# A change to a kernel

A Trainium2 kernel in raw Bass for eight cores. Each change is traced through the code before it is run; then its result is given, and at the end why.

## The inputs

From the reference program:

~~~python
D_MODEL = 1024
BATCH = 8
SEQ = 2048
DEPTH = 1
MEM_LEN = 256
HG_HEADS = 4
HG_DIM = 128
HG_WIDTH = HG_HEADS * HG_DIM
HG_CHUNK = 64
DA_HEADS = 4
DA_QK_DIM = 64
DA_V_DIM = 2 * DA_QK_DIM
DA_QK_WIDTH = DA_HEADS * 2 * DA_QK_DIM
DA_WIDTH = DA_HEADS * DA_V_DIM
ROPE_DIM = DA_QK_DIM // 4
ROPE_THETA = 500000.0
Q_BLOCK = 128
MIX_WIDTH = HG_WIDTH + DA_WIDTH
XA_HEADS = 4
XA_DIM = D_MODEL // XA_HEADS
N_EXPERTS = 16
EC_FACTOR = 2
D_FF_EXPERT = 2 * D_MODEL
LN_EPS = 1e-5
RMS_EPS = 1e-6
DEEPNORM_ALPHA = (2.0 * DEPTH) ** 0.25
DEEPNORM_BETA = (8.0 * DEPTH) ** -0.25
IN_SIZES = (HG_WIDTH, HG_WIDTH, HG_WIDTH, HG_WIDTH, HG_WIDTH, DA_QK_WIDTH, DA_QK_WIDTH, DA_WIDTH)
IN_COLS = sum(IN_SIZES)
IN_OFFSETS = tuple(sum(IN_SIZES[:i + 1]) for i in range(len(IN_SIZES) - 1))
def setup_inputs(seed: int = 0) -> dict:
    key = jax.random.key(seed)
    ks = jax.random.split(key, 32)
    f32 = jnp.float32
    nrm = lambda k, shape, scale: jax.random.normal(k, shape, f32) * scale
    gain = lambda k, shape: 1.0 + 0.02 * jax.random.normal(k, shape, f32)
    return {
        'x': nrm(ks[0], (BATCH, SEQ, D_MODEL), 1.0),
        'mem': nrm(ks[1], (BATCH, MEM_LEN, D_MODEL), 1.0),
        'emb_ln_g': gain(ks[2], (D_MODEL,)),
        'emb_ln_b': nrm(ks[3], (D_MODEL,), 0.02),
        'w_in': nrm(ks[4], (DEPTH, D_MODEL, IN_COLS), D_MODEL ** -0.5),
        'hg_lb_logits': nrm(ks[5], (2, DEPTH + 1, HG_WIDTH), 0.1),
        'hg_norm_g': gain(ks[6], (DEPTH, HG_WIDTH)),
        'da_lambda_q1': nrm(ks[7], (DEPTH, DA_QK_DIM), 0.1),
        'da_lambda_k1': nrm(ks[8], (DEPTH, DA_QK_DIM), 0.1),
        'da_lambda_q2': nrm(ks[9], (DEPTH, DA_QK_DIM), 0.1),
        'da_lambda_k2': nrm(ks[10], (DEPTH, DA_QK_DIM), 0.1),
        'da_subln_g': gain(ks[11], (DEPTH, DA_V_DIM)),
        'w_mix_out': nrm(ks[12], (DEPTH, MIX_WIDTH, D_MODEL), MIX_WIDTH ** -0.5 * DEEPNORM_BETA),
        'ln1_g': gain(ks[13], (DEPTH, D_MODEL)),
        'ln1_b': nrm(ks[14], (DEPTH, D_MODEL), 0.02),
        'xa_wq': nrm(ks[15], (DEPTH, D_MODEL, D_MODEL), D_MODEL ** -0.5),
        'xa_wk': nrm(ks[16], (DEPTH, D_MODEL, D_MODEL), D_MODEL ** -0.5),
        'xa_wv': nrm(ks[17], (DEPTH, D_MODEL, D_MODEL), D_MODEL ** -0.5),
        'xa_wo': nrm(ks[18], (DEPTH, D_MODEL, D_MODEL), D_MODEL ** -0.5 * DEEPNORM_BETA),
        'ln2_g': gain(ks[19], (DEPTH, D_MODEL)),
        'ln2_b': nrm(ks[20], (DEPTH, D_MODEL), 0.02),
        'w_router': nrm(ks[21], (DEPTH, D_MODEL, N_EXPERTS), D_MODEL ** -0.5),
        'w_gate': nrm(ks[22], (DEPTH, N_EXPERTS, D_MODEL, D_FF_EXPERT), D_MODEL ** -0.5),
        'w_up': nrm(ks[23], (DEPTH, N_EXPERTS, D_MODEL, D_FF_EXPERT), D_MODEL ** -0.5),
        'w_down': nrm(ks[24], (DEPTH, N_EXPERTS, D_FF_EXPERT, D_MODEL), D_FF_EXPERT ** -0.5 * DEEPNORM_BETA),
        'ln3_g': gain(ks[25], (DEPTH, D_MODEL)),
        'ln3_b': nrm(ks[26], (DEPTH, D_MODEL), 0.02),
    }
~~~

## The kernel

This version passes the check below. Parts that the changes do not touch are left out, as marked.

~~~python
import contextlib
import math
import numpy as np
import concourse.bass as bass
import concourse.mybir as mybir
from concourse.bass_utils import run_bass_kernel_spmd
F32 = mybir.dt.float32
F32R = mybir.dt.float32r
U32 = mybir.dt.uint32
AF = mybir.ActivationFunctionType
ALU = mybir.AluOpType
AX = mybir.AxisListType
T = 2048
# ... lines 14 to 20 left out
def build():
    nc = bass.Bass("TRN2", target_bir_lowering=False)
    def din(name, shape):
# ... lines 24 to 29 stand in the diff
    w_dv_d = din("w_dv", [128, 4096])
    w_mix_d = din("w_mix", [D, D])
    wq_d = din("xa_wq", [D, D])
    wk_d = din("xa_wk", [D, D])
    wv_d = din("xa_wv", [D, D])
    wo_d = din("xa_wo", [D, D])
    wr_d = din("w_router", [D, 16])
# ... lines 37 to 58 left out
    with st:
        def sem(name):
            return st.enter_context(nc.semaphore(name))
        def at(name, off, shape, dt=F32):
            return nc.alloc_sbuf_tensor_at(name, list(shape), dt, offset=16512 + off)
        RA = at("RA", 0, [128, 16384], F32R)
        RB = at("RB", 65536, [128, 16384], F32R)
# ... lines 66 to 72 left out
        cols = at("cols", 210496, [128, 64])
# ... lines 74 to 76 left out
        ctok = at("ctok", 211136, [128, 16])
        zsel_t = at("zsel", 211200, [128, 320], F32R)
        ropeC_t = at("ropeC", 131072, [128, 2048])
        ropeS_t = at("ropeS", 131072 + 8192, [128, 2048])
        rotk_t = at("rotk", 180224, [128, 2048], F32R)
        qkw_t = at("qkw", 180224 + 8192, [128, 2048], F32R)
        zacc_t = at("zacc", 180224 + 16384, [128, 1024])
# ... lines 84 to 90 stand in the diff
        oneh_t = at("oneh", 65536 + 4 * 12288, [128, 2048])
        sgt_t = at("sgt", 65536 + 4 * 14336, [128, 512])
        psum = st.enter_context(nc.psum_tensor("psum", [128, 4096], F32))
        ps = [psum[:, 512 * i:512 * (i + 1)] for i in range(8)]
        ident, aI, onesR = ident_t[:, :], aI_t[:, :], onesR_t[:, :]
        def Rb(off, n):
            return SR[:, off:off + n]
        def Fb(off, n):
            return FA[:, off:off + n]
        def ps4(b):
            return ps[b].rearrange("p (a c) -> p a c", c=128)
# ... lines 102 to 104 left out
        hT = RA[:, :].rearrange("p (j t) -> p j t", t=T)
        catT = RB[:, :].rearrange("p (j t) -> p j t", t=T)
# ... lines 107 to 123 left out
        def ln_stats_dve(dve, lo, hi, s_v, v0, s_a, a0):
# ... lines 125 to 129 left out
            dve.tensor_scalar(rstd, var, LN_EPS, None, ALU.add).then_inc(s_v, 1)
            dve.wait_ge(s_a, a0 + 2)
            dve.scalar_tensor_tensor(nmr, mean, -1.0, rstd, ALU.mult, ALU.mult).then_inc(s_v, 1)
        def ln_affine_dve(dve, xb, dst, s_v, v0, s_a, a0):
            dve.wait_ge(s_a, a0 + 4)
            dve.tensor_tensor(xb, xb, gB, ALU.mult).then_inc(s_v, 1)
# ... lines 136 to 211 left out
        def prm_dve(dve):
# ... lines 213 to 215 left out
            dve.tensor_copy(cols[:, 48:64], ps[0][:, 0:16]).then_inc(s_prv, 1)
            dve.wait_ge(s_prv, 1)
            dve.tensor_tensor(c_lb, psl[:, :, 1, :], psl[:, :, 0, :], ALU.subtract).then_inc(s_prv, 1)
            dve.wait_ge(s_pra, 1)
            dve.tensor_scalar(cols[:, 0:8], cols[:, 0:8], 1.0, None, ALU.add).then_inc(s_prv, 1)
            dve.wait_ge(s_prv, 3)
            dve.reciprocal(cols[:, 0:8], cols[:, 0:8]).then_inc(s_prv, 1)
            dve.wait_ge(s_prv, 4)
            dve.tensor_scalar(cols[:, 8:16], cols[:, 0:8], -1.0, 1.0, ALU.mult, ALU.add).then_inc(s_prv, 1)
            dve.wait_ge(s_prv, 5)
            dve.tensor_scalar(cols[:, 40:48], cols[:, 8:16], 0.5, None, ALU.mult).then_inc(s_prv, 1)
            dve.wait_ge(s_prv, 6)
            dve.tensor_tensor(cols[:, 24:32], cols[:, 0:8], cols[:, 40:48], ALU.add).then_inc(s_prv, 1)
            dve.wait_ge(s_prp, 3)
            dve.tensor_scalar(cols[:, 16:20], ps[1][:, 0:4], math.sqrt(128.0), None, ALU.mult).then_inc(s_prv, 1)
            dve.tensor_scalar(cols[:, 20:21], ps[2][:, 0:1], math.sqrt(128.0) * (1.0 - LAMBDA_INIT), None, ALU.mult).then_inc(s_prv, 1)
            dve.wait_ge(s_prm, 112)
            dve.tensor_tensor(lmb[:, 0, :], lmb[:, 0, :], lmb[:, 1, :], ALU.mult).then_inc(s_prv, 1)
            dve.tensor_tensor(lmb[:, 2, :], lmb[:, 2, :], lmb[:, 3, :], ALU.mult).then_inc(s_prv, 1)
            dve.wait_ge(s_prv, 11)
            dve.reduce_sum(cols[:, 22:23], lmb[:, 0, :], axis=AX.X).then_inc(s_prv, 1)
            dve.reduce_sum(cols[:, 23:24], lmb[:, 2, :], axis=AX.X).then_inc(s_prv, 1)
            dve.wait_ge(s_pra, 2)
            dve.tensor_tensor(cols[:, 21:22], cols[:, 23:24], cols[:, 22:23], ALU.subtract).then_inc(s_prv, 1)
            dve.wait_ge(s_prv, 14)
            dve.tensor_scalar(cols[:, 21:22], cols[:, 21:22], -LAMBDA_INIT, None, ALU.add).then_inc(s_prv, 1)
        def prm_act(act):
            act.wait_ge(s_prv, 2)
            act.activation(cols[:, 0:8], cols[:, 0:8], AF.Exp).then_inc(s_pra, 1)
            act.wait_ge(s_prv, 13)
            act.activation(cols[:, 22:24], cols[:, 22:24], AF.Exp).then_inc(s_pra, 1)
        def projB(pe, w, tb, bank):
# ... lines 248 to 254 stand in the diff
        wrot = [Rb(4096 + i * 1024, 1024).rearrange("p (j c) -> p j c", c=128) for i in range(4)]
        wdv = Rb(8192, 4096).rearrange("p (j c) -> p j c", c=512)
        VTM = RB[:, 0:8192].rearrange("p (a c) -> p a c", c=512)
        rot = [RB[:, 14336:16384], rotk_t[:, :]]
# ... lines 259 to 262 left out
        oa, ob = oab[:, 0:512], oab[:, 512:1024]
        zinv, osq = zr[:, 0:512], zr[:, 512:1024]
        ones_lo, ones_hi, mean64 = zsel_t[:, 0:128], zsel_t[:, 64:192], zsel_t[:, 192:320]
        epsc = cols[:, 22:23]
# ... lines 267 to 274 left out
        s_dsq, s_dss = sem("da_squared"), sem("da_square_sum")
        s_dna, s_dnv = sem("da_norm_scalar"), sem("da_norm_vector")
        def da_prefetch_pool(pool):
            pool.dma_start(out=zsel_t[:, :], in_=c_zsel).then_inc(s_zsel, 16)
            for i in range(4):
                pool.dma_start(out=Rb(4096 + i * 1024, 1024), in_=w_rot_d[i]).then_inc(s_rotw, 16)
            pool.dma_start(out=Rb(8192, 4096), in_=w_dv_d).then_inc(s_dvw, 16)
        def qk_w_pool(pool, i):
            if i >= 2:
# ... lines 284 to 299 stand in the diff
                for w in range(2):
                    sp.wait_ge(s_pjs, 8 * hh + 4 * w + 4)
# ... lines 302 to 304 left out
        def proj_pe(pe, hh, b, js):
            i = 2 * hh + b // 4
            bank = 6 if hh else b % 2
# ... lines 308 to 318 left out
        def scores_pe(pe, n):
            g, kc = divmod(n, 16)
            hh, qb = divmod(g, 4)
# ... lines 322 to 330 left out
        def av_pe(pe, n):
            g, kc = divmod(n, 16)
# ... lines 333 to 345 left out
            if kc == 15:
                pe.wait_ge(s_dz, (DZ - 1) * (g + 1))
# ... lines 348 to 350 left out
        def zinv_pe(pe, g, c):
            if c == 0:
                pe.wait_ge(s_dna, 4 * g + 2)
            else:
                pe.wait_ge(s_dnv, 4 * g + 1)
            r = slice(64 * c, 64 * c + 64)
            pe.matmul(ps[7], mean64[r, :], zinv[r, :], start=True, stop=True).then_inc(s_drb, 1)
        def square_sum_pe(pe, g):
            pe.wait_ge(s_dsq, g + 1)
            pe.matmul(ps[7], onesR, osq, start=True, stop=True).then_inc(s_dss, 1)
        def da_pe(pe):
            pe.wait_ge(s_rotw, 64)
            for r in range(8):
# ... lines 364 to 366 left out
                for x in range(2):
                    projB(pe, wrot[2 * w + x], tb, 2 * (r % 2) + x).then_inc(s_rpj, 1)
# ... lines 369 to 383 left out
            for n in range(256):
                g, kc = divmod(n, 16)
# ... lines 386 to 389 left out
                if hh < 3 and b < 8 and p < 6:
                    proj_pe(pe, hh + 1, b, ((0, 1), (2, 3), (4,), (5,), (6,), (7,))[p])
# ... lines 392 to 398 stand in the diff
            square_sum_pe(pe, 15)
        def proj_act(act, hh, b):
            act.wait_ge(s_pj, 8 * hh + b + 1)
            act.copy(qkT[hh % 2][b // 4][:, (b % 4) * 512:(b % 4 + 1) * 512], ps[6 if hh else b % 2]).then_inc(s_pjs, 1)
        def zinv_act(act, g):
            act.wait_ge(s_zp, g + 1)
# ... lines 405 to 410 stand in the diff
            act.wait_ge(s_dna, 4 * g + 3)
            act.activation(ob, ps[7], AF.Exp, scale=-0.5).then_inc(s_dna, 1)
        def da_act(act):
            for tc in range(0, 16, 2):
                act.wait_ge(s_vpj, tc + 1)
                act.copy(VTM[:, tc, :], ps[4 + tc % 4]).then_inc(s_vsa, 1)
# ... lines 417 to 419 left out
            for n in range(256):
                g, kc = divmod(n, 16)
                hh, l = divmod(n, 64)
                act.wait_ge(s_ds, n + 1)
                if n >= 4:
                    g4, k4 = divmod(n - 4, 16)
                    act.wait_ge(s_dav, n - 3)
                    act.wait_ge(s_dz, (DZ - 1) * g4 + min(max(k4, 1), DZ - 1))
                act.activation(E3[n % 4], psum[:, 1024 * (n % 2):1024 * (n % 2) + 1024], AF.Exp, scale=0.125).then_inc(s_de, 1)
                b, p = divmod(l, NP)
                if hh < 3 and b < 8 and p == 6:
# ... lines 431 to 439 stand in the diff
            cs = slice(tb * 512, (tb + 1) * 512)
            dst, bank = rot[w][:, cs], 2 * (r % 2)
            dve.wait_ge(s_rpj, 2 * r + 2)
            dve.tensor_tensor(rtmp[r % 2], ps[bank + 1], ropeS[:, cs], ALU.mult).then_inc(s_rope, 1)
            dve.tensor_tensor(dst, ps[bank], ropeC[:, cs], ALU.mult).then_inc(s_rope, 1)
            dve.wait_ge(s_rope, 3 * r + 2)
            dve.tensor_tensor(dst, dst.bitcast(F32), rtmp[r % 2], ALU.add).then_inc(s_rope, 1)
        def z_dve(dve, n):
            g, kc = divmod(n, 16)
            e = E3[n % 4].bitcast(F32)
            dve.wait_ge(s_de, n + 1)
            if kc > 1:
                dve.wait_ge(s_dz, (DZ - 1) * g + kc - 1)
# ... lines 453 to 455 left out
            dve.tensor_tensor(zr if kc == DZ - 1 else zacc, before, e, ALU.add).then_inc(s_dz, 1)
        def out_dve(dve, g):
            hh, qb = divmod(g, 4)
            dve.wait_ge(s_dna, 4 * g + 4)
            dve.scalar_tensor_tensor(catT[:, 4 + hh, qb * 512:(qb + 1) * 512], oa, cols[:, 20:21], ob, ALU.mult, ALU.mult).then_inc(s_dnv, 1)
        def evict_dve(dve, g):
            dve.wait_ge(s_dav, 16 * (g + 1))
            if g:
                dve.wait_ge(s_dnv, 4 * g)
            dve.tensor_copy(oab, psum[:, 2048:3072]).then_inc(s_dev, 1)
        def first_dve(dve, g):
            dve.wait_ge(s_drb, 2 * g + 1)
            dve.wait_ge(s_dev, g + 1)
            dve.tensor_tensor(oa, oa, ps[7], ALU.mult).then_inc(s_dnv, 1)
        def second_dve(dve, g):
            dve.wait_ge(s_drb, 2 * g + 2)
            dve.scalar_tensor_tensor(ob, ob, cols[:, 21:22], ps[7], ALU.mult, ALU.mult).then_inc(s_dnv, 1)
            dve.wait_ge(s_dnv, 4 * g + 2)
            dve.tensor_tensor(oa, oa, ob, ALU.add).then_inc(s_dnv, 1)
        def da_dve(dve):
# ... lines 476 to 482 left out
            for n in range(256):
                g, kc = divmod(n, 16)
                if g and kc == 0:
                    evict_dve(dve, g - 1)
                if 1 <= kc < DZ:
                    z_dve(dve, n)
                if g and kc == 4:
# ... lines 490 to 496 stand in the diff
            second_dve(dve, 15)
            out_dve(dve, 15)
        NB = 32
        def hb(k):
            u, i = divmod(k, 4)
# ... lines 502 to 567 stand in the diff
            return sum(1 for n in range(k) if hb(n)[1])
        def hg_sp(sp):
# ... lines 570 to 597 stand in the diff
            if k:
                pe.wait_ge(s_ko, k)
            for a in range(4):
                ins = pe.transpose(ps4(2)[:, a, :], k_in[p][:, a * 128:(a + 1) * 128].bitcast(F32), ident)
            ins.then_inc(s_tr, 1)
        def scores_hg_pe(pe, k):
            di = hb(k)[1]
            p = k % 2
            pe.wait_ge(s_qi, k + 1)
            if di:
                pe.wait_ge(s_kf, adds_before(k + 1))
            if k:
                pe.wait_ge(s_mk, k)
            for a in range(4):
                e = slice(64, 128) if di else slice(0, 64)
                o = slice(0, 64) if di else slice(64, 128)
                kk, qq = k_in[p][:, a * 128:(a + 1) * 128], q_in[k % 3][:, a * 128:(a + 1) * 128]
                pe.matmul(ps4(3)[:, a, o], kk, qq[:, o], start=True, stop=True)
                if di:
                    ins = pe.matmul(ps4(3)[:, a, e], k_first[:, a, :], qq[:, e], start=True, stop=True)
                else:
                    ins = pe.matmul(ps4(3)[e, a, e], kk[:, e], qq[:, e], start=True, stop=True)
            ins.then_inc(s_at, 1)
# ... lines 621 to 628 stand in the diff
                a = 3 - m if di else m
                ins = pe.matmul(ps4(5 + k % 2)[:, m, :], koTM[:, a, :], vh[hh][:, 4 * tb + a, :], start=True, stop=True)
            ins.then_inc(s_dd, 1)
        def out_hg_pe(pe, k):
            hh, di, i, tb = hb(k)
            p = k % 2
            pe.wait_ge(s_mk, k + 1)
            if k and hb(k - 1)[1]:
# ... lines 637 to 697 stand in the diff
            if k >= 2:
                act.wait_ge(s_ou, k - 1)
# ... lines 700 to 713 stand in the diff
                act.wait_ge(s_dd, k)
            act.copy(koTM, ps4(2)).then_inc(s_ko, 1)
        def out_hg_act(act, k):
            hh, di, i, tb = hb(k)
# ... lines 718 to 797 stand in the diff
            dve.wait_ge(s_dd, k + 1)
            dve.wait_ge(s_ex, 3 * k + 2)
            if k:
                dve.wait_ge(s_sr, nsr(k))
            for m in range(4):
                pair = ps4(5 + p)[:, m, :]
                if i == 0 and m == 0:
# ... lines 805 to 813 stand in the diff
                dve.wait_ge(s_ou, k - 1)
            tri = tri2[hb(k)[1]]
            dve.tensor_tensor(att[k % 2], ps4(3), tri[:, None, :].broadcast_to([128, 4, 128]), ALU.mult).then_inc(s_mk, 1)
        def out_hg_dve(dve, k):
            hh, di, i, tb = hb(k)
            if di:
                dst = tbs(catT[:, hh, :], tb)
# ... lines 821 to 864 stand in the diff
            for q in range(4):
# ... lines 866 to 889 left out
        def pl_act(act, s_m, s_p, s_a, s_v):
            for tc in range(16):
# ... lines 892 to 896 left out
                act.copy(hT[:, 0:4, tc * 128:(tc + 1) * 128], ps4(4 + p0)).then_inc(s_a, 1)
# ... lines 898 to 1435 left out
        with nc.Block() as block:
            @block.tensor
            def _(pe):
# ... lines 1439 to 1456 left out
            def _(act):
# ... lines 1458 to 1476 left out
            def _(dve):
# ... lines 1478 to 1496 left out
            def _(pool):
# ... lines 1498 to 1514 left out
            def _(sp):
# ... lines 1516 to 1534 left out
def _consts():
# ... lines 1536 to 1543 left out
    c["c_ones"] = np.ones((128, 128), np.float32)
    c["c_triu"] = np.triu(np.ones((128, 128), np.float32))
    c["c_tril"] = np.tril(np.ones((128, 128), np.float32))
    rm = np.ones((128, 512), np.float32)
    rm[:, [0, 64, 192, 320, 448]] = 0.0
    c["c_rmask"] = rm
    inv = 1.0 / (500000.0 ** (np.arange(0, 16, 2, dtype=np.float32) / 16.0))
    ang = np.arange(T, dtype=np.float32)[None, :] * inv[:, None]
    C = np.tile(np.concatenate([np.cos(ang), np.cos(ang)]), (8, 1)).astype(np.float32)
# ... lines 1553 to 1558 left out
def _part(w):
    return np.ascontiguousarray(w.reshape(8, 128, -1).transpose(1, 0, 2)).reshape(128, -1)
# ... lines 1561 to 1569 left out
def _hg_cols(w_in):
    return np.stack([_part(w_in[:, base + h * 128:base + (h + 1) * 128]) for base in range(0, 2560, 512) for h in range(4)])
# ... lines 1572 to 1575 left out
_NC_CACHE = {}
def _prep_inputs(inp):
# ... lines 1578 to 1584 stand in the diff
        "w_router": f(inp["w_router"])[0],
        "w_gate_up": np.concatenate([_ffn_layout(f(inp["w_gate"])[0]), _ffn_layout(f(inp["w_up"])[0])], axis=3),
# ... lines 1587 to 1605 left out
~~~

## The check

Each version is built for the chip and then run in the instruction-level simulator with its race detector on. The run must end, and the outputs must be finite and agree with the reference within bounds. A version can fail by a data race, a semaphore race, a deadlock, NaN or inf, wrong values, a read of memory that it has not written, or a refusal by the build. The simulator fills memory that was never written with NaN and refuses most reads of bytes that still belong to an earlier tile.

## Change 1, to the kernel above

~~~diff
--- before.py
+++ after.py
@@ -24,6 +24,7 @@
         return nc.dram_tensor(name, list(shape), F32, kind="ExternalInput").ap()
     x_d = din("x", [T, D])
     mem_d = din("mem", [256, D])
+    w_v_d = din("w_v", [128, 4096])
     w_hg_d = din("w_hg", [20, 128, 1024])
     w_rot_d = din("w_rot", [4, 128, 1024])
     w_qk_d = din("w_qk", [8, 128, 1024])
@@ -84,7 +85,7 @@
         oab_t = at("oab", 180224 + 20480, [128, 1024])
         zr_t = at("zr", 180224 + 24576, [128, 1024], F32R)
         hgx_t = at("hgx", 180224, [128, 7168])
-        hgn_t = at("hgn", 131072 + 4 * 10240, [128, 1536])
+        hgn_t = at("hgn", 131072 + 4 * 10752, [128, 1536])
         rmask_t = at("rmask", 180224 + 4 * 2688, [128, 384], F32R)
         acc_t = at("acc", 0, [128, 16384])
         xst_t = at("xst", 65536 + 4 * 10240, [128, 2048])
@@ -248,7 +249,7 @@
             for j in range(8):
                 ins = pe.matmul(ps[bank], w[:, j, :], hT[:, j, tb * 512:(tb + 1) * 512], start=j == 0, stop=j == 7)
             return ins
-        DZ = 10
+        DZ = 13
         NP = 7
         qkT = [[Rb(b * 4096 + w * 2048, 2048) for w in range(2)] for b in range(2)]
         E3 = [Rb(8192 + i * 1024, 1024) for i in range(4)]
@@ -284,16 +285,8 @@
                 pool.wait_ge(s_pj, 4 * (i - 1))
             pool.dma_start(out=qkw_t[:, (i % 2) * 1024:(i % 2 + 1) * 1024], in_=w_qk_d[i]).then_inc(s_qkw[i % 2], 16)
         def da_pool(pool):
-            for i in range(4):
+            for i in range(8):
                 qk_w_pool(pool, i)
-            for hh in range(4):
-                for qb in range(4):
-                    da_square_pool(pool, 4 * hh + qb)
-                    if qb % 2 == 0 and hh < 2:
-                        qk_w_pool(pool, 2 * hh + 4 + qb // 2)
-        def da_square_pool(pool, g):
-            pool.wait_ge(s_dnv, 4 * g + 3)
-            pool.tensor_tensor(osq, oa, oa, ALU.mult).then_inc(s_dsq, 1)
         def da_sp(sp):
             sp.wait_ge(s_rope, 24)
             for hh in range(4):
@@ -392,7 +385,7 @@
                 av_pe(pe, n)
                 if g and kc in (4, 6):
                     zinv_pe(pe, g - 1, (kc - 4) // 2)
-                if g and kc == 8:
+                if g and kc == 10:
                     square_sum_pe(pe, g - 1)
             zinv_pe(pe, 15, 0)
             zinv_pe(pe, 15, 1)
@@ -405,6 +398,9 @@
             act.activation(ps[7], ps[7], AF.Ln).then_inc(s_dna, 1)
             act.wait_ge(s_dna, 4 * g + 1)
             act.activation(zinv, ps[7], AF.Exp, scale=-1.0).then_inc(s_dna, 1)
+        def square_act(act, g):
+            act.wait_ge(s_dnv, 4 * g + 3)
+            act.activation(osq, oa, AF.Square).then_inc(s_dsq, 1)
         def root_act(act, g):
             act.wait_ge(s_dss, g + 1)
             act.activation(ps[7], ps[7], AF.Ln, bias=epsc).then_inc(s_dna, 1)
@@ -431,9 +427,12 @@
                     proj_act(act, hh + 1, b)
                 if g and kc == 1:
                     zinv_act(act, g - 1)
-                if g and kc == 9:
+                if g and kc == 8:
+                    square_act(act, g - 1)
+                if g and kc == 11:
                     root_act(act, g - 1)
             zinv_act(act, 15)
+            square_act(act, 15)
             root_act(act, 15)
         def rope_dve(dve, r):
             w, tb = divmod(r, 4)
@@ -490,7 +489,7 @@
                     first_dve(dve, g - 1)
                 if g and kc == 6:
                     second_dve(dve, g - 1)
-                if g and kc == 10:
+                if g and kc == 13:
                     out_dve(dve, g - 1)
             evict_dve(dve, 15)
             first_dve(dve, 15)
@@ -502,66 +501,58 @@
             hh, di = divmod(u, 2)
             return hh, di, i, (3 - i if di else i)
         FX = hgx_t
-        T_t, Q_t = FX[:, 0:2048], FX[:, 2048:4096]
-        LP = [FX[:, 4096:4608], FX[:, 4608:5120]]
-        eA, nrmB, rm = [FX[:, 5120 + 512 * i:5632 + 512 * i] for i in range(3)]
-        tri2 = [FX[:, 6656:6784], FX[:, 6784:6912]]
-        dec = [FX[:, 6912:6916], FX[:, 6916:6920]]
-        ends = [FX[:, 6920:6925], FX[:, 6925:6930]]
-        last = [FX[:, 6930:6931], FX[:, 6931:6932]]
-        nrmA = hgn_t[:, 0:512]
-        Zf = [hgn_t[:, 512 + 512 * i:1024 + 512 * i].rearrange("p (m c) -> p m c", c=128) for i in range(2)]
+        T_t = [FX[:, 512 * i:512 * (i + 1)] for i in range(4)]
+        Q_t = [FX[:, 2048 + 512 * i:2560 + 512 * i] for i in range(6)]
+        LP = [FX[:, 5120:5632], FX[:, 5632:6144]]
+        eA, rm = FX[:, 6144:6656], FX[:, 6656:7168]
+        Zf = [hgn_t[:, 512 * i:512 + 512 * i].rearrange("p (m c) -> p m c", c=128) for i in range(2)]
+        tri2 = [hgn_t[:, 1024:1152], hgn_t[:, 1152:1280]]
+        dec = [hgn_t[:, 1280 + 4 * i:1284 + 4 * i] for i in range(3)]
+        ends = [hgn_t[:, 1292 + 8 * i:1300 + 8 * i] for i in range(2)]
         vh = [RB[:, 2048 * (h + 1):2048 * (h + 2)].rearrange("p (a c) -> p a c", c=128) for h in range(3)] + [Rb(0, 2048).rearrange("p (a c) -> p a c", c=128)]
-        k_first = Rb(11776, 512).rearrange("p (a c) -> p a c", c=128)
+        vh012 = RB[:, 2048:8192].rearrange("p (h t) -> p h t", t=2048)
         q_in = [Rb(2048 + i * 512, 512) for i in range(3)]
         k_in = [Rb(3584 + i * 512, 512) for i in range(2)]
         koTM = Rb(4608, 512).rearrange("p (a c) -> p a c", c=128)
         att = [Rb(5120 + i * 512, 512).rearrange("p (a c) -> p a c", c=128) for i in range(2)]
         Sr = [Rb(6144 + i * 512, 512).rearrange("p (m c) -> p m c", c=128) for i in range(2)]
         hgw = [Rb(7168 + i * 1024, 1024).rearrange("p (j c) -> p j c", c=128) for i in range(3)]
-        nsq = Rb(10240, 512)
+        k_first = Rb(10240, 512).rearrange("p (a c) -> p a c", c=128)
+        wv4 = Rb(2048, 4096).rearrange("p (j c) -> p j c", c=512)
+        nsq = [Rb(2048 + i * 512, 512) for i in range(16)]
+        G_t = [FX[:, 512 * i:512 * (i + 1)] for i in range(14)] + [hgn_t[:, 0:512], hgn_t[:, 512:1024]]
         def nsr(k):
             return 4 * k - (k + 3) // 4
-        def tbs(t, tb):
-            return t[:, tb * 512:(tb + 1) * 512]
-        def unit_f(u):
-            return [("f", u // 2, u % 2, hb(4 * u + i)[3]) for i in range(4)]
         def turn_pieces(k):
-            if k == -2:
-                return unit_f(0) + [("q", 0, 0, b) for b in range(4)] + [("v", 0, 0, b) for b in range(4)]
-            if not 0 <= k <= NB:
-                return []
             out = []
-            hh, di, i, tb = hb(k)
-            if k < NB:
-                if hh < 3 and (di, i) in ((0, 3), (1, 0)):
-                    out += [("v", hh + 1, 0, 2 * di), ("v", hh + 1, 0, 2 * di + 1)]
-                if i == 2 and k // 4 + 1 < 8:
-                    out += unit_f(k // 4 + 1)
-                    if di == 1:
-                        out += [("q", hh + 1, 0, b) for b in range(4)]
-            if k >= 1 and hb(k - 1)[1] == 1:
-                ph, _, pi, ptb = hb(k - 1)
-                out.append(("g", ph, 0, ptb))
+            if k % 2 == 0 and 0 <= k + 4 < NB:
+                for n in (k + 4, k + 5):
+                    out.append(("f", hb(n)[0], hb(n)[1], hb(n)[3]))
+                if (k + 4) % 8 == 0 or (k + 2) % 8 == 0:
+                    h, b = ((k + 4) // 8, 0) if (k + 4) % 8 == 0 else ((k + 2) // 8, 2)
+                    out += [("q", h, 0, b), ("q", h, 0, b + 1)]
+            if k >= NB - 2:
+                n = 5 * (k - NB + 2)
+                out += [("g", i // 4, 0, i % 4) for i in range(n, 16 if k == NB else n + 5)]
             return out
-        PIECES = [(k, p) for k in range(-2, NB + 1) for p in turn_pieces(k)]
+        PIECES = [(k, p) for k in range(-4, NB + 1) for p in turn_pieces(k)]
         PFIRST = {}
         for n, (k, p) in enumerate(PIECES):
             PFIRST.setdefault(k, n)
-        NACT = [sum(1 for _, p in PIECES[:n] if p[0] != "g") for n in range(len(PIECES) + 1)]
         SLICES = []
         for _, p in PIECES:
-            if (p[0], p[1], p[2]) not in SLICES:
-                SLICES.append((p[0], p[1], p[2]))
-        SLAST = [max(n for n, (_, p) in enumerate(PIECES) if (p[0], p[1], p[2]) == s) for s in SLICES]
+            if p[0:3] not in SLICES:
+                SLICES.append(p[0:3])
+        SLAST = [max(n for n, (_, p) in enumerate(PIECES) if p[0:3] == s) for s in SLICES]
         PIDX = {p: n for n, (_, p) in enumerate(PIECES)}
+        PBANK = (0, 1, 4)
         s_hgw = [sem("hg_w_loaded%d" % i) for i in range(3)]
-        s_hgc = sem("hg_consts_loaded")
-        s_pp, s_pa = sem("hg_projected"), sem("hg_projection_taken")
+        s_hgc, s_hgv = sem("hg_consts_loaded"), sem("hg_v_w_loaded")
+        s_pp, s_pa, s_vp, s_va, s_vv = sem("hg_projected"), sem("hg_projection_taken"), sem("hg_v_projected"), sem("hg_v_scalar"), sem("hg_v_vector")
         s_tr, s_at, s_dd, s_ou, s_ss = sem("hg_transposed"), sem("hg_scores"), sem("hg_pairs"), sem("hg_out"), sem("hg_square_sum")
         s_ln, s_ex, s_ko, s_oc, s_na = sem("hg_log_f"), sem("hg_exp"), sem("hg_k_turned"), sem("hg_out_copied"), sem("hg_norm_scalar")
-        s_sr, s_kf = sem("hg_states_rounded"), sem("hg_k_first")
-        s_sc, s_en, s_la, s_kk, s_qi, s_ki = sem("hg_scanned"), sem("hg_ends"), sem("hg_last"), sem("hg_k"), sem("hg_q_in"), sem("hg_k_in")
+        s_sr, s_kf, s_sq = sem("hg_states_rounded"), sem("hg_k_first"), sem("hg_squared")
+        s_sc, s_qi, s_ki = sem("hg_scanned"), sem("hg_q_in"), sem("hg_k_in")
         s_st, s_mk, s_oa, s_nv = sem("hg_states"), sem("hg_masked"), sem("hg_out_added"), sem("hg_norm_vector")
         s_col = sem("hg_columns")
         def adds_before(k):
@@ -570,28 +561,45 @@
             sp.dma_start(out=tri2[0], in_=c_triu).then_inc(s_hgc, 16)
             sp.dma_start(out=tri2[1], in_=c_tril).then_inc(s_hgc, 16)
             sp.dma_start(out=rm, in_=c_rmask).then_inc(s_hgc, 16)
+        def slice_pool(pool, n):
+            c, hh, di = SLICES[n]
+            if n >= 3:
+                pool.wait_ge(s_pp, SLAST[n - 3] + 1)
+            pool.dma_start(out=Rb(7168 + (n % 3) * 1024, 1024), in_=w_hg_d["qvgf".index(c) * 4 + hh + 4 * di]).then_inc(s_hgw[n % 3], 16)
+        def k_first_pool(pool, k):
+            n = adds_before(k)
+            pool.wait_ge(s_ki, k + 1)
+            if n:
+                pool.wait_ge(s_at, k if k % 4 else k - 4)
+            pool.tensor_copy(k_first[:, :, 64:128], k_in[k % 2].rearrange("p (a c) -> p a c", c=128)[:, :, 64:128].bitcast(F32)).then_inc(s_kf, 1)
         def hg_pool(pool):
-            for n, (c, hh, di) in enumerate(SLICES):
-                if n >= 3:
-                    pool.wait_ge(s_pp, SLAST[n - 3] + 1)
-                pool.dma_start(out=Rb(7168 + (n % 3) * 1024, 1024), in_=w_hg_d["qvgf".index(c) * 4 + hh + 4 * di]).then_inc(s_hgw[n % 3], 16)
+            for n in range(3):
+                slice_pool(pool, n)
+                if n == 1:
+                    pool.dma_start(out=Rb(2048, 4096), in_=w_v_d).then_inc(s_hgv, 16)
+            for k in range(-4, NB + 1):
+                if 0 <= k + 1 < NB and hb(k + 1)[1]:
+                    k_first_pool(pool, k + 1)
+                for n in range(3, len(SLICES)):
+                    if PIECES[SLAST[n - 3]][0] == k:
+                        slice_pool(pool, n)
         def piece_pe(pe, n):
             c, hh, di, tb = PIECES[n][1]
             sl = SLICES.index((c, hh, di))
-            w, bank = hgw[sl % 3], n % 2
             pe.wait_ge(s_hgw[sl % 3], 16 * (sl // 3 + 1))
-            if n >= 2:
-                if PIECES[n - 2][1][0] == "g":
-                    pe.wait_ge(s_nv, 4 * (n - 1 - NACT[n - 1]))
-                else:
-                    pe.wait_ge(s_pa, NACT[n - 1])
-            if c == "v":
-                for a in range(4):
-                    for j in range(8):
-                        ins = pe.matmul(ps4(bank)[:, a, :], hT[:, j, tb * 512 + a * 128:tb * 512 + (a + 1) * 128], w[:, j, :], start=j == 0, stop=j == 7)
-                ins.then_inc(s_pp, 1)
-            else:
-                projB(pe, w, tb, bank).then_inc(s_pp, 1)
+            if n >= 3:
+                pe.wait_ge(s_pa, n - 2)
+            projB(pe, hgw[sl % 3], tb, PBANK[n % 3]).then_inc(s_pp, 1)
+        def v_pe(pe):
+            pe.wait_ge(s_hgv, 16)
+            for tc in range(16):
+                if tc >= 4:
+                    pe.wait_ge((s_va, s_vv)[tc % 2], (tc - 4) // 2 + 1)
+                for j in range(8):
+                    ins = pe.matmul(ps[(2, 3, 5, 6)[tc % 4]], hT[:, j, tc * 128:(tc + 1) * 128], wv4[:, j, :], start=j == 0, stop=j == 7)
+                ins.then_inc(s_vp, 1)
+            pe.wait_ge(s_va, 8)
+            pe.wait_ge(s_vv, 8)
         def turn_k_pe(pe, k):
             p = k % 2
             pe.wait_ge(s_ki, k + 1)
@@ -621,8 +629,6 @@
         def pairs_pe(pe, k):
             hh, di, i, tb = hb(k)
             pe.wait_ge(s_ko, k + 1)
-            if i == 0:
-                pe.wait_ge(s_pa, NACT[PIDX[("v", hh, 0, 3)] + 1])
             if k >= 2:
                 pe.wait_ge(s_st, 4 * (k - 1))
             for m in range(4):
@@ -637,61 +643,72 @@
                 pe.wait_ge(s_oa, adds_before(k))
             elif k:
                 pe.wait_ge(s_oc, k - adds_before(k))
+            pe.wait_ge(s_sr, nsr(k + 1))
             for m in range(4):
                 a = 3 - m if di else m
                 inter = m > 0 or i > 0
                 ins = pe.matmul(ps4(7)[:, a, :], vh[hh][:, 4 * tb + a, :], att[p][:, a, :], start=True, stop=not inter)
                 if inter:
-                    pe.wait_ge(s_sr, nsr(k) + m + (1 if i else 0))
                     ins = pe.matmul(ps4(7)[:, a, :], Sr[p][:, m, :], q_in[k % 3][:, a * 128:(a + 1) * 128], start=False, stop=True)
             ins.then_inc(s_ou, 1)
-        def square_hg_pe(pe, m):
-            pe.wait_ge(s_na, 5 * m + 1)
-            pe.matmul(ps[4], onesR, nsq, start=True, stop=True).then_inc(s_ss, 1)
         def hg_pe(pe):
-            pe.wait_ge(s_col, 5)
-            for k in range(-2, NB + 1):
+            pe.wait_ge(s_col, 2)
+            for k in range(-4, NB + 1):
+                if k == -1:
+                    v_pe(pe)
+                if k >= 1:
+                    out_hg_pe(pe, k - 1)
                 if 0 <= k + 1 < NB:
                     turn_k_pe(pe, k + 1)
                     scores_hg_pe(pe, k + 1)
-                n0 = PFIRST.get(k, 0)
-                for n in range(n0, n0 + len(turn_pieces(k))):
+                mine = range(PFIRST.get(k, 0), PFIRST.get(k, 0) + len(turn_pieces(k)))
+                for n in mine[:1]:
                     piece_pe(pe, n)
                 if 0 <= k + 1 < NB:
                     pairs_pe(pe, k + 1)
-                if 0 <= k < NB:
-                    out_hg_pe(pe, k)
-                if k >= 1 and hb(k - 1)[1]:
-                    square_hg_pe(pe, adds_before(k - 1))
+                for n in mine[1:]:
+                    piece_pe(pe, n)
+            for n in range(16):
+                pe.wait_ge(s_sq, n + 1)
+                if n >= 4:
+                    pe.wait_ge(s_nv, 2 * (n - 4) + 1)
+                pe.matmul(ps[(2, 3, 5, 6)[n % 4]], onesR, nsq[n], start=True, stop=True).then_inc(s_ss, 1)
         def piece_act(act, n):
-            c, hh, di, tb = PIECES[n][1]
+            turn, (c, hh, di, tb) = PIECES[n]
             act.wait_ge(s_pp, n + 1)
-            u = 2 * hh + di
+            src = ps[PBANK[n % 3]]
             if c == "f":
-                if u:
-                    act.wait_ge(s_ki, 4 * u)
-                act.activation(tbs(T_t, tb), ps[n % 2], AF.Tanh, scale=0.5).then_inc(s_pa, 1)
+                k = 8 * hh + 4 * di + (3 - tb if di else tb)
+                if k >= 4:
+                    act.wait_ge(s_ki, k - 3)
+                act.activation(T_t[k % 4], src, AF.Tanh, scale=0.5).then_inc(s_pa, 1)
             elif c == "q":
-                if u:
-                    act.wait_ge(s_qi, 4 * u)
-                act.activation(tbs(Q_t, tb), ps[n % 2], AF.Silu).then_inc(s_pa, 1)
+                if hh:
+                    act.wait_ge(s_qi, 8 * hh - 4 if tb < 2 else 8 * hh)
+                act.activation(Q_t[(4 * hh + tb) % 6], src, AF.Silu).then_inc(s_pa, 1)
             else:
-                act.copy(vh[hh][:, 4 * tb:4 * tb + 4, :], ps4(n % 2)).then_inc(s_pa, 1)
+                i = 4 * hh + tb
+                if i < 14:
+                    act.wait_ge(s_ki, NB)
+                else:
+                    act.wait_ge(s_st, 4 * NB)
+                act.activation(G_t[i], src, AF.Silu).then_inc(s_pa, 1)
         def log_f_act(act, k):
             hh, di, i, tb = hb(k)
             c = di * 4 + hh
+            act.wait_ge(s_pa, PIDX[("f", hh, di, tb)] + 1)
             if k >= 2:
                 act.wait_ge(s_ki, k - 1)
-            act.activation(LP[k % 2], tbs(T_t, tb), AF.Ln, bias=cols[:, 24 + c:25 + c], scale=cols[:, 40 + c:41 + c]).then_inc(s_ln, 1)
+            act.activation(LP[k % 2], T_t[k % 4], AF.Ln, bias=cols[:, 24 + c:25 + c], scale=cols[:, 40 + c:41 + c]).then_inc(s_ln, 1)
         def exp_act(act, k):
             act.wait_ge(s_sc, 3 * k + 3)
             if k:
                 act.wait_ge(s_qi, k)
             act.activation(eA, LP[k % 2], AF.Exp).then_inc(s_ex, 1)
-            act.wait_ge(s_en, k + 1)
-            if k >= 2:
-                act.wait_ge(s_st, 4 * (k - 1))
-            act.activation(dec[k % 2], ends[k % 2][:, 1:5], AF.Exp).then_inc(s_ex, 1)
+            if k >= 3:
+                act.wait_ge(s_st, 4 * (k - 2))
+                act.wait_ge(s_sr, nsr(k - 2))
+            act.activation(dec[k % 3], ends[k % 2][:, 0:8:2], AF.Exp).then_inc(s_ex, 1)
             act.activation(LP[k % 2], LP[k % 2], AF.Exp, scale=-1.0).then_inc(s_ex, 1)
         def states_act(act, k):
             i, p = k % 4, k % 2
@@ -700,14 +717,7 @@
             for m in range(0 if i else 1, 4):
                 act.wait_ge(s_st, 4 * k + m)
                 z = Zf[p][:, m - 1, :] if m else Zf[1 - p][:, 3, :]
-                g = dec[p][:, m - 1:m] if m else dec[p][:, 3:4]
-                act.activation(Sr[p][:, m, :], z, AF.Identity, scale=g).then_inc(s_sr, 1)
-        def k_first_act(act, k):
-            n = adds_before(k)
-            act.wait_ge(s_ki, k + 1)
-            if n:
-                act.wait_ge(s_at, k if k % 4 else k - 4)
-            act.copy(k_first[:, :, 64:128], k_in[k % 2].rearrange("p (a c) -> p a c", c=128)[:, :, 64:128].bitcast(F32)).then_inc(s_kf, 1)
+                act.activation(Sr[p][:, m, :], z, AF.Identity, scale=dec[k % 3][:, m:m + 1]).then_inc(s_sr, 1)
         def turn_k_act(act, k):
             act.wait_ge(s_tr, k + 1)
             if k:
@@ -718,80 +728,63 @@
             if di == 0:
                 act.wait_ge(s_ou, k + 1)
                 act.copy(tbs(catT[:, hh, :], tb), ps[7]).then_inc(s_oc, 1)
-        def norm_act(act, k, part):
-            hh, di, i, tb = hb(k)
-            m = adds_before(k)
-            if part == 0:
-                act.wait_ge(s_oa, m + 1)
-                if m:
-                    act.wait_ge(s_nv, 4 * (m - 1) + 2)
-                act.activation(nsq, tbs(catT[:, hh, :], tb).bitcast(F32), AF.Square).then_inc(s_na, 1)
-            elif part == 1:
-                act.wait_ge(s_ss, m + 1)
-                if m:
-                    act.wait_ge(s_nv, 4 * m)
-                act.activation(nrmB, ps[4], AF.Ln, bias=epsc).then_inc(s_na, 1)
-                n = PIDX[("g", hh, 0, tb)]
-                act.wait_ge(s_pp, n + 1)
-                act.activation(nrmA, ps[n % 2], AF.Exp, scale=-1.0).then_inc(s_na, 1)
-                act.wait_ge(s_nv, 4 * m + 1)
-                act.activation(nrmA, nrmA, AF.Ln, bias=1.0).then_inc(s_na, 1)
-            else:
-                act.wait_ge(s_nv, 4 * m + 2)
-                act.activation(nrmB, nrmB, AF.Exp).then_inc(s_na, 1)
+        def tbs(t, tb):
+            return t[:, tb * 512:(tb + 1) * 512]
         def hg_act(act):
             act.wait_ge(s_col, 3)
-            for k in range(-2, NB + 1):
-                n0 = PFIRST.get(k, 0)
-                norm = k >= 1 and hb(k - 1)[1]
+            for k in range(-4, NB + 1):
+                if 0 <= k + 2 < NB:
+                    exp_act(act, k + 2)
+                if 0 <= k + 3 < NB:
+                    log_f_act(act, k + 3)
                 if 0 <= k + 1 < NB:
-                    if hb(k + 1)[1]:
-                        k_first_act(act, k + 1)
                     turn_k_act(act, k + 1)
+                if k >= 1:
+                    out_hg_act(act, k - 1)
                 if 0 <= k < NB:
                     states_act(act, k)
+                n0 = PFIRST.get(k, 0)
                 for n in range(n0, n0 + len(turn_pieces(k))):
-                    if PIECES[n][1][0] != "g":
-                        piece_act(act, n)
-                if k + 2 < NB:
-                    log_f_act(act, k + 2)
-                if norm:
-                    norm_act(act, k - 1, 0)
-                if k + 2 < NB:
-                    exp_act(act, k + 2)
-                if 0 <= k < NB:
-                    out_hg_act(act, k)
-                if norm:
-                    norm_act(act, k - 1, 1)
-                    norm_act(act, k - 1, 2)
+                    piece_act(act, n)
+                if k == -2:
+                    for tc in range(0, 16, 2):
+                        act.wait_ge(s_vp, tc + 1)
+                        act.copy(vh012[:, :, tc * 128:(tc + 1) * 128], ps4((2, 3, 5, 6)[tc % 4])[:, 0:3, :])
+                        act.copy(vh[3][:, tc, :], ps4((2, 3, 5, 6)[tc % 4])[:, 3, :]).then_inc(s_va, 1)
+            act.wait_ge(s_oa, 16)
+            for n in range(16):
+                act.activation(nsq[n], tbs(catT[:, n // 4, :], n % 4).bitcast(F32), AF.Square).then_inc(s_sq, 1)
+            for n in range(16):
+                b = ps[(2, 3, 5, 6)[n % 4]]
+                act.wait_ge(s_ss, n + 1)
+                act.activation(b, b, AF.Ln, bias=epsc).then_inc(s_na, 1)
+                act.wait_ge(s_na, 2 * n + 1)
+                act.activation(b, b, AF.Exp, scale=-0.5).then_inc(s_na, 1)
         def scan_dve(dve, k):
             hh, di, i, tb = hb(k)
-            c = di * 4 + hh
             p = k % 2
             Pv = LP[p][:, ::-1] if di else LP[p]
             first = Pv.rearrange("p (m h c) -> p m h c", h=2, c=64)[:, :, 0, :]
             dve.wait_ge(s_ln, k + 1)
-            dve.tensor_tensor_scan(Pv, rm, Pv, 0.0, ALU.mult, ALU.add).then_inc(s_sc, 1)
-            dve.tensor_scalar(tbs(T_t, tb), tbs(T_t, tb), cols[:, 32 + c:33 + c], cols[:, 56 + c:57 + c], ALU.mult, ALU.add).then_inc(s_kk, 1)
+            dve.tensor_tensor_scan(Pv, rm, Pv, ends[1 - p][:, 7:8] if i else 0.0, ALU.mult, ALU.add).then_inc(s_sc, 1)
             dve.wait_ge(s_sc, 3 * k + 1)
-            dve.tensor_copy(ends[p][:, 0:4], Pv[:, 63::128]).then_inc(s_sc, 1)
-            dve.tensor_copy(last[p], Pv[:, 511:512]).then_inc(s_la, 1)
+            dve.tensor_copy(ends[p], Pv[:, 63::64]).then_inc(s_sc, 1)
             dve.wait_ge(s_sc, 3 * k + 2)
-            if k:
-                dve.wait_ge(s_la, k)
-            dve.tensor_tensor(ends[p][:, 4:5], ends[p][:, 0:1], last[1 - p], ALU.add).then_inc(s_en, 1)
-            dve.tensor_tensor(first, first, ends[p][:, 0:4, None].broadcast_to([128, 4, 64]), ALU.subtract).then_inc(s_sc, 1)
+            dve.tensor_tensor(first, first, ends[p][:, 0:8:2, None].broadcast_to([128, 4, 64]), ALU.subtract).then_inc(s_sc, 1)
         def in_dve(dve, k):
             hh, di, i, tb = hb(k)
+            c = di * 4 + hh
             dve.wait_ge(s_ex, 3 * k + 1)
+            dve.wait_ge(s_pa, PIDX[("q", hh, 0, tb)] + 1)
+            if k == 0:
+                dve.wait_ge(s_vp, 16)
             if k >= 3:
                 dve.wait_ge(s_ou, k - 2)
-            dve.tensor_tensor(q_in[k % 3], tbs(Q_t, tb), eA, ALU.mult).then_inc(s_qi, 1)
+            dve.scalar_tensor_tensor(q_in[k % 3], Q_t[(4 * hh + tb) % 6], cols[:, 32 + c:33 + c], eA, ALU.mult, ALU.mult).then_inc(s_qi, 1)
             dve.wait_ge(s_ex, 3 * k + 3)
-            dve.wait_ge(s_kk, k + 1)
             if k >= 2:
                 dve.wait_ge(s_at, k - 1)
-            dve.tensor_tensor(k_in[k % 2], tbs(T_t, tb), LP[k % 2], ALU.mult).then_inc(s_ki, 1)
+            dve.scalar_tensor_tensor(k_in[k % 2], T_t[k % 4], -1.0, LP[k % 2], ALU.add, ALU.mult).then_inc(s_ki, 1)
         def states_dve(dve, k):
             hh, di, i, tb = hb(k)
             p = k % 2
@@ -805,9 +798,8 @@
                     dve.tensor_copy(Zf[p][:, 0, :], pair).then_inc(s_st, 1)
                     continue
                 z = Zf[p][:, m - 1, :] if m else Zf[1 - p][:, 3, :]
-                g = dec[p][:, m - 1:m] if m else dec[p][:, 3:4]
                 dve.wait_ge(s_st, 4 * k + m)
-                dve.scalar_tensor_tensor(Zf[p][:, m, :], z, g, pair, ALU.mult, ALU.add).then_inc(s_st, 1)
+                dve.scalar_tensor_tensor(Zf[p][:, m, :], z, dec[k % 3][:, m:m + 1], pair, ALU.mult, ALU.add).then_inc(s_st, 1)
         def mask_dve(dve, k):
             dve.wait_ge(s_at, k + 1)
             if k >= 2:
@@ -821,44 +813,35 @@
                 dve.wait_ge(s_ou, k + 1)
                 dve.wait_ge(s_oc, 4 * (hh + 1))
                 dve.tensor_tensor(dst, dst.bitcast(F32), ps[7], ALU.add).then_inc(s_oa, 1)
-        def norm_dve(dve, k, part):
-            hh, di, i, tb = hb(k)
-            m = adds_before(k)
-            dst = tbs(catT[:, hh, :], tb)
-            if part == 0:
-                dve.wait_ge(s_na, 5 * m + 3)
-                dve.tensor_scalar(nrmA, nrmA, 1e30, None, ALU.min).then_inc(s_nv, 1)
-                dve.wait_ge(s_na, 5 * m + 4)
-                dve.scalar_tensor_tensor(nrmB, nrmB, -0.5, nrmA, ALU.mult, ALU.subtract).then_inc(s_nv, 1)
-            else:
-                n = PIDX[("g", hh, 0, tb)]
-                dve.wait_ge(s_na, 5 * m + 5)
-                dve.tensor_tensor(dst, dst.bitcast(F32), nrmB, ALU.mult).then_inc(s_nv, 1)
-                dve.wait_ge(s_nv, 4 * m + 3)
-                dve.scalar_tensor_tensor(dst, ps[n % 2], cols[:, 16 + hh:17 + hh], dst.bitcast(F32), ALU.mult, ALU.mult).then_inc(s_nv, 1)
         def hg_dve(dve):
             dve.tensor_scalar(cols[:, 32:40], cols[:, 40:48], -1.0, None, ALU.mult).then_inc(s_col, 1)
-            dve.tensor_scalar(cols[:, 56:64], cols[:, 24:32], -1.0, 1.0, ALU.mult, ALU.add).then_inc(s_col, 1)
-            dve.memset(ps[3], 0.0).then_inc(s_col, 1)
-            dve.memset(last[1], 0.0).then_inc(s_col, 1)
             dve.tensor_scalar(k_first[:, :, 0:64], ident[:, None, 0:64].broadcast_to([128, 4, 64]), 0.0, None, ALU.mult).then_inc(s_col, 1)
+            dve.memset(ends[1], 0.0).then_inc(s_col, 1)
             dve.wait_ge(s_hgc, 48)
-            dve.wait_ge(s_col, 5)
-            for k in range(-2, NB + 1):
-                norm = k >= 1 and hb(k - 1)[1]
+            dve.wait_ge(s_col, 3)
+            for k in range(-4, NB + 1):
+                if k == -2:
+                    for tc in range(1, 16, 2):
+                        dve.wait_ge(s_vp, tc + 1)
+                        dve.tensor_copy(vh012[:, :, tc * 128:(tc + 1) * 128], ps4((2, 3, 5, 6)[tc % 4])[:, 0:3, :])
+                        dve.tensor_copy(vh[3][:, tc, :], ps4((2, 3, 5, 6)[tc % 4])[:, 3, :]).then_inc(s_vv, 1)
                 if 0 <= k < NB:
                     states_dve(dve, k)
-                if k + 2 < NB:
-                    scan_dve(dve, k + 2)
+                if 0 <= k + 2 < NB:
+                    in_dve(dve, k + 2)
                 if 0 <= k + 1 < NB:
                     mask_dve(dve, k + 1)
-                if k + 2 < NB:
-                    in_dve(dve, k + 2)
-                if 0 <= k < NB:
-                    out_hg_dve(dve, k)
-                if norm:
-                    norm_dve(dve, k - 1, 0)
-                    norm_dve(dve, k - 1, 1)
+                if 0 <= k + 3 < NB:
+                    scan_dve(dve, k + 3)
+                if k >= 1:
+                    out_hg_dve(dve, k - 1)
+            for n in range(16):
+                dst = tbs(catT[:, n // 4, :], n % 4)
+                dve.wait_ge(s_na, 2 * n + 2)
+                dve.tensor_tensor(dst, dst.bitcast(F32), ps[(2, 3, 5, 6)[n % 4]], ALU.mult).then_inc(s_nv, 1)
+                dve.wait_ge(s_nv, 2 * n + 1)
+                dve.wait_ge(s_pa, PIDX[("g", n // 4, 0, n % 4)] + 1)
+                dve.scalar_tensor_tensor(dst, G_t[n], cols[:, 16 + n // 4:17 + n // 4], dst.bitcast(F32), ALU.mult, ALU.mult).then_inc(s_nv, 1)
         PLV, PLA = 8, 5
         wfull = Rb(0, 8192).rearrange("p (j c) -> p j c", c=1024)
         def pl_pool(pool, w_d, s_w):
@@ -1578,7 +1561,7 @@
     f = lambda a: np.ascontiguousarray(np.asarray(a, dtype=np.float32))
     w_in = f(inp["w_in"])[0]
     shared = {
-        "w_hg": _hg_cols(w_in),
+        "w_v": _part(w_in[:, 512:1024]), "w_hg": _hg_cols(w_in),
         "w_rot": _rot_cols(w_in), "w_qk": _qk_cols(w_in), "w_dv": _part(w_in[:, 3584:4096]),
         "w_mix": f(inp["w_mix_out"])[0],
         "xa_wq": f(inp["xa_wq"])[0], "xa_wk": f(inp["xa_wk"])[0], "xa_wv": f(inp["xa_wv"])[0], "xa_wo": f(inp["xa_wo"])[0],
~~~

### Trace

1. The diff, in order.
- New input `w_v` [128, 4096]; `hgn_t` moves from element 10240 to 10752 of the region at 131072.
- `DZ` goes from 10 to 13. The Pool square becomes `square_act`; the kc slots of `square_sum_pe`, `root_act` and `out_dve` shift.
- HG tiles: `T_t`, `Q_t`, `LP`, `eA`, `rm`, `Zf`, `tri2`, `dec` (three copies), `ends` (8 columns), `k_first`, `wv4`, `nsq`, `G_t`; `last` disappears.
- Piece schedule: turns from -4, banks (0, 1, 4), 16 weight slices, V made at once in `v_pe` on banks 2, 3, 5, 6; `k_first` is copied by Pool.
- `log_f_act`, `exp_act`, `scan_dve`, `in_dve`, `states_*` rewritten; the norm moves to a tail; `memset(ps[3])` removed.
- `_prep_inputs` adds `w_v`.

2. DA with `DZ` = 13. `z_dve` runs kc 1..12, so `s_dz` rises 12 per group, matching `(DZ - 1) * (g + 1)`. For group g: `second_dve(g-1)` at kc 6, `square_act` at kc 8 waiting `s_dnv` 4(g-1)+3, `square_sum_pe` at kc 10, `root_act` at kc 11, `out_dve` at kc 13. Each waits only on earlier slots, but for `second_dve`, which waits on `zinv_pe` at kc 6, itself behind `first_dve` at kc 4, so no cycle appears. `osq` is the second half of `zr`, rewritten at kc 12; its guard is in the left-out lines before the add, and the slot order is the former one shifted. `oa` is overwritten by `evict_dve` after `s_dnv` 4g, which follows `out_dve`, which follows the square. The printed lines close this.

3. The removed Pool block also held the wait `s_dnv` ≥ 63 ahead of `hg_pool`. Does Pool now load `hgw` (Rb 7168..10240) and `wv4` (Rb 2048..6144) over live `qkT` and `E3`? `da_sp` ends at `s_pjs` 32, well before DA ends, and the former `hg_sp` had no wait before loading `tri2` into FX 6656.., which is `osq`. The passing kernel therefore had some phase ordering for SP in the left-out block lines. Whether Pool has the same is not printed; this stays a possible race, not an established one.

4. HG space. `hgw` ends at 10240, `k_first` takes 10240..10752, `hgn_t` 10752..12288, and the region ends at 12288 (131072 + 49152 = 180224). Inside `hgn_t`: `Zf` to 1024, `tri2` to 1280, `dec` 1280..1292, `ends` 1292..1308. FX: T 0..2048, Q 2048..5120, LP to 6144, eA to 6656, rm to 7168. No overlap.

5. Pieces. Turn -4: f0, f1, q0 b0, b1; turn -2: f2, f3, q0 b2, b3; turn 0: f4, f5; turn 4: f8, f9 and q1 b0, b1; turn 26: f30, f31; turns 30, 31, 32: g 0..4, 5..9, 10..15. Slices number 16, and each is loaded before its turn: slice 3 at turn -2 for turn 4, slice 15 at turn 30 for turn 32. `Q_t` slot 0 for head 1 tb 2 waits `s_qi` 8, which is block 7, the last reader of head 0 tb 0. `T_t[k % 4]` waits `s_ki` k-3, which is block k-4. These close.

6. V. tc 4 waits `s_va` 1 and tc 5 `s_vv` 1, and `v_pe` ends on 8 and 8, so banks 2, 3, 5, 6 are free before `turn_k_pe(0)`. The first of each pair of copies carries no increment; the Trainium skill states that the ScalarE and VectorE queues are strict FIFO, so the second's increment follows it. `q_in[0]` over `wv4` waits `s_vp` 16. `vh[h]` for h < 3 lies in `catT` slot h+1, written first by `out_hg_act(8(h+1))` after `s_ou` 8(h+1)+1, past the last reader.

7. `memset(ps[3])` is gone. With di 0 the scores leave partitions 64..127, columns 0..63 of each chunk unwritten, yet `mask_dve` reads the whole bank. V's tc 1, 5, 9, 13 filled bank 3 with finite values and `c_triu` multiplies them by 0. No NaN comes from here.

8. Opening order. Act at turn -3 runs `log_f(0)`, DVE `scan(0)`. Turn -2: Act `exp(0)`, `log_f(1)`, pieces 4..7, V copies; DVE V copies, `in(0)`, `scan(1)`. PE at turn -1 runs V, which needs `w_v` loaded, pieces 4..7 taken and, from tc 4 on, the V copies of Act and DVE. No cycle. `ends[p]` is rewritten in `scan(k)` after `s_ln` k+1, issued after `exp(k-1)`, so `exp(k-2)` has read it.

9. The decay arithmetic. Formerly `ends[p][:, 4:5]` was `ends[p][:, 0:1]` plus `last[1 - p]`: the first half chunk plus the previous block's last 64 tokens, and `dec[3]` carried the state across blocks. That sum is removed. Now the carry must come through `dve.tensor_tensor_scan(Pv, rm, Pv, ends[1 - p][:, 7:8] if i else 0.0, ALU.mult, ALU.add)`, with `dec[k % 3][:, 0:1]` = exp of `ends[p][:, 0]`.
Does the initial value survive element 0? The recurrence is state = `rm[t]` * state + `Pv[t]`. `_consts` has `rm[:, [0, 64, 192, 320, 448]] = 0.0`, and the diff has no hunk there. So `rm[0]` is 0, the initial value is multiplied by 0, and `Pv[0]` restarts from itself. The segments still restart at 0, 64, 192, 320, 448, so `ends[7]` is the sum over 448..511, the right carry, but it is discarded.

10. Effect, block k = 1 (i = 1). `Zf[0][:, 3, :]` is referenced to position 448 of block 0; the next reference is position 64 of block 1. The factor should cover 128 tokens; `dec[0]` covers 64. With the lower bound near 0.5, f averages about 0.75, so 64 logs sum to about -19, and the state entering block 1 is too large by roughly e^19. Is it too small to matter? The state's late keys carry exp(-LP) of about e^19 and early `q_in` another e^19; the right dec e^-38 balances them, and e^-19 does not. The inter-chunk term at m = 0 is thus about 1e8 times too large. The same state feeds `states_dve` at m = 0. This holds for i = 1, 2, 3 of every head and direction.

11. Finite? Errors near e^19 to e^24, squared and summed over 128 channels, stay far below the fp32 limit, and the norm brings the head output back to ordinary size, pointing the wrong way. Inf is unlikely.

12. The tail. `nsq` covers Rb 2048..10240 over `q_in` through `hgw`; Act waits `s_oa` 16 after taking all g pieces, so the PE readers are past. `G_t[13]` over `rm` waits `s_ki` 32, and `G_t[14..15]` over `Zf` wait `s_st` 128. Substituting `(T-1)` with `cols[:, 32+c]` on q is sound: 1 - f = -cols40 * (T-1).

13. Weighing. The lost carry of step 9 is certain on every schedule and yields finite wrong numbers. The Pool ordering of step 3 is only possible, resting on left-out lines. The forecast is wrong values.

Verdict before the run: it gives wrong values (chance of passing: 4 in 100).

### Result

The version was refused by the build.

~~~text
AssertionError: Valid range for Ln on the Scalar Engine is [-1.8446744073709552e19, 1.8446744073709552e19], got 8.348912e19
~~~

## Trying a fix

Steps 9 and 10 found this. The lost carry inflates the head output; its sum of squares, 8.348912e19, is what the tail's `AF.Ln` reads, above the 1.8446744073709552e19 limit. Column 0 of `rm` must be 1 so that `ends[1 - p][:, 7:8]` survives; blocks with `i` = 0 start from 0.0.

~~~diff
--- before.py
+++ after.py
@@ -1529,5 +1529,5 @@
     c["c_tril"] = np.tril(np.ones((128, 128), np.float32))
     rm = np.ones((128, 512), np.float32)
-    rm[:, [0, 64, 192, 320, 448]] = 0.0
+    rm[:, [64, 192, 320, 448]] = 0.0
     c["c_rmask"] = rm
     inv = 1.0 / (500000.0 ** (np.arange(0, 16, 2, dtype=np.float32) / 16.0))
~~~

With `rm` equal to 1 at column 0, `ends[p][:, 0]` becomes the previous block's last 64 logs plus this block's first 64, so `dec` again covers 128 tokens. The subtraction of `ends` cancels the carry inside the first half chunk, and columns 64, 192, 320 and 448 still restart. No space or count changes. The remaining risk is the Pool phase order, which rests on left-out lines, or a tail fault not yet reached. Chance of passing: 86 in 100.

The patched version passed the check.

The pass confirms that the dropped carry caused the refusal; the patched version was not run on a chip. The try gives the tail's `AF.Ln` as the reader outright, though the message names no instruction; the pass fits that reading without proving it. The patch cures the fault, adds no order and gives up no part of the change. The Pool risk in the forecast rests on left-out lines; this run reported no race. No other printed place needs mending.

## Why change 1 failed

A scan applies its multiplier to the initial value before it adds the first element. A carry passed as the initial value therefore needs a 1 at position 0 of the mask, and the initial value 0.0 is what starts a fresh state.

Before the change the zero at position 0 was harmless: the scan always started from 0.0, and the carry was added outside it through `last`.

The build refuses this version, so no program exists and nothing reaches a chip.

The trace in hindsight. Step 9 found the cause. Step 11 stopped short. Its clause "Errors near e^19 to e^24, squared and summed over 128 channels, stay far below the fp32 limit" is true, but it tests only for overflow. The step then goes straight to the norm, without asking whether a function between the sum and the norm takes a narrower range. The next reader of that sum is printed: `act.activation(b, b, AF.Ln, bias=epsc)`.

The step's own numbers reach the limit. e^19 squared is about 3e16, or 4e18 over 128 channels; e^24 squared is about 7e20, above 1.8e19. Step 13 repeats the omission where it says that the lost carry "yields finite wrong numbers": the version was refused before it gave any output.

Step 3's possible Pool race concerns lines that the patched version leaves as they are, and its run with the race detector reported none. The order that step 3 looked for is likely in the left-out lines. The space sums of step 4 and the schedule counts of step 5 hold on recount.

To carry over. When a carry moves into a scan's initial value, check that the mask at element 0 is not zero. When a fault inflates values, follow them to the first function with a bounded input, such as `Ln`, before forecasting merely wrong numbers.
